# A change to a kernel

A Trainium2 kernel in raw Bass. Each change is traced through the code before it is run; then its result is given, and at the end why.

## The inputs

From the reference program:

~~~python
D_MODEL = 1024
BATCH = 1
SEQ = 256
DEPTH = 2
CHUNK = 64
N_A_LAYERS = DEPTH // 2
N_B_LAYERS = DEPTH - N_A_LAYERS
EPS = 1e-6
MA_HEADS = 8
MA_QK = 64
MA_V = D_MODEL // MA_HEADS
MA_CONV = 4
MA_QK_COLS = 2 * MA_HEADS * MA_QK
MA_PROJ = MA_QK_COLS + 2 * D_MODEL + 2 * MA_HEADS
SB_HEADS = 16
SB_DIM = D_MODEL // SB_HEADS
SB_BLOCK = 128
PEER_HEADS = 8
PEER_NKEYS = 128
PEER_EXPERTS = PEER_NKEYS * PEER_NKEYS
PEER_QDIM = 256
PEER_TOPK = 16
PEER_BLOCK = 128
N_EVEN = (DEPTH + 1) // 2
N_ODD = DEPTH // 2
DIFF_HEADS = 4
DIFF_QK_DIM = 64
DIFF_V_DIM = 2 * DIFF_QK_DIM
ATTN_Q_BLOCK = 128
MOBA_HEADS = 4
MOBA_HEAD_DIM = 128
MOBA_BLOCK = 256
MOBA_TOPK = 3
MOBA_Q_CHUNK = 64
DIFF_QK_W = DIFF_HEADS * 2 * DIFF_QK_DIM
DIFF_V_W = DIFF_HEADS * DIFF_V_DIM
MOBA_W = MOBA_HEADS * MOBA_HEAD_DIM
HY_IN_W = 2 * DIFF_QK_W + DIFF_V_W + 3 * MOBA_W
HY_MIX_W = DIFF_V_W + MOBA_W
GLA_HEADS = 4
GLA_K_W = D_MODEL // 2
GLA_V_W = D_MODEL
GLA_DK = GLA_K_W // GLA_HEADS
LN_EPS = 1e-5
def setup_inputs(seed=0):
    out = dict(first_inputs(seed))
    for name, value in second_inputs(seed + 1).items():
        if name != "x":
            out[name + "_2"] = value
    return out
def setup_inputs(seed=0):
    import zlib
    import numpy as np
    out = dict(_drawn_inputs(seed))
    spreads = {}
    factors = {'ada_b': 3.009,
     'norm_mix_g': 5.918,
     'norm_ffn_g': 4.028,
     'ma_hnorm_g': 7.322,
     'kv_ada_b': 8.0,
     'kv_norm_g': 7.892,
     'k_norm_g': 8.0,
     'sb_q_norm_g': 8.0,
     'diff_lambda_2': 2.998,
     'diff_subln_2': 30.19,
     'gla_b_gate_2': 8.0,
     'gla_norm_2': 26.594}
    for name, (base, spread) in spreads.items():
        noise = np.random.default_rng([zlib.crc32(name.encode()), seed]).standard_normal(out[name].shape)
        drawn = base * np.exp(spread * noise) if base else spread * noise
        out[name] = jnp.asarray(drawn.astype(out[name].dtype))
    for name, factor in factors.items():
        out[name] = (out[name] * factor).astype(out[name].dtype)
    return out
~~~

## The kernel

This version passes the check below. Parts that the changes do not touch are left out, as marked.

~~~python
import numpy as np
import concourse.bass as bass
from concourse import mybir
from concourse.alu_op_type import AluOpType as ALU
from contextlib import ExitStack
D = 1024
T = 256
TB = T // 128
RING = 4
SPLITS = 3
EPS = 1e-6
LN_EPS = 1e-5
ALPHA = 4.0 ** 0.25
# ... lines 14 to 20 stand in the diff
SPLIT_BEFORE, SPLIT_AT, SPLIT_TILES = {}, {}, []
N_TILES = 0
for _name, _n in TILES:
    FIRST[_name] = N_TILES
# ... lines 25 to 32 left out
def build(nc, io, out):
# ... lines 34 to 40 left out
    with ctx:
        def sem(name):
            return ctx.enter_context(nc.semaphore(name))
# ... lines 44 to 47 left out
        ident = sbuf("ident", [128, 128])
        iota = sbuf("iota", [128, 128])
        stat = sbuf("stat", [128, 256])
# ... lines 51 to 61 left out
        rows = arena[:, 8 * T:8 * T + 3 * D].rearrange("p (r n) -> p r n", r=3)
        tok = arena[:, 8 * T + 3 * D:8 * T + 5 * D].rearrange("p (a n) -> p a n", a=TB)
        COMMON = 8 * T + 5 * D
        SHIFT, SCALE, GAIN = range(3)
# ... lines 66 to 81 left out
        class Chain:
            def __init__(self, eng, name):
                self.eng, self.sem, self.n = eng, sem(name), 0
            def __call__(self, *instructions):
# ... lines 86 to 88 left out
                self.eng.wait_ge(self.sem, self.n)
        after_dve = Chain(dve, "dve_step_done")
# ... lines 91 to 93 left out
        consts_in = sem("consts_in")
        x_in = sem("x_in")
        c_in = sem("c_in")
        bias_in = sem("bias_in")
        silu_c_ready = sem("silu_c_ready")
        mod_row_ready = sem("mod_row_ready")
# ... lines 100 to 106 stand in the diff
        src_ready = sem("src_ready")
        turned = sem("turned")
# ... lines 109 to 115 stand in the diff
        hidden_high = sem("hidden_high_ready")
        hidden_ready = sem("hidden_ready")
        gate_w_high = sem("gate_weight_high")
        gate_w_ready = sem("gate_weight_split")
        out_done = sem("out_done")
# ... lines 121 to 136 left out
        def rests_pool(t0, n):
            for t in range(t0, t0 + n):
                pool.wait_ge(high_ready, SPLIT_AT[t] + 1)
                w = split_w(t)
                pool.tensor_tensor(w[:, REST, :], ring[:, t % RING, :], w[:, HIGH, :].bitcast(fp32), ALU.subtract).then_inc(split_ready, 1)
# ... lines 142 to 151 left out
        def lin_cols(t, dst):
            pe.wait_ge(split_ready, SPLIT_AT[t] + 1)
            w = split_w(t)
            for c in range(8):
                mm = passes(dst, lambda part: w[:, part, c * 128:(c + 1) * 128], lambda part: hTsplit[:, part, c, :], c == 0, c == 7)
# ... lines 157 to 161 left out
        def gate_w_dve(n, src):
            dve.wait_ge(gate_w_high, n + 1)
            dve.tensor_tensor(gate_w(REST), src, gate_w(HIGH).bitcast(fp32), ALU.subtract).then_inc(gate_w_ready, 1)
        X_TURNS = {9: 4, 13: 5, 14: 6, 16: 7}
# ... lines 166 to 176 stand in the diff
                for q in range(4):
                    c = 4 * cg + q
                    mm = pe.transpose(ps[:, 4 + g, q * 128:(q + 1) * 128], src[:, tb, c * 128:(c + 1) * 128], ident[:])
                mm.then_inc(turned, 1)
        def turn_act(n, dst=hTsplit[:, HIGH]):
            for g in range(4):
                tb, cg = divmod(g, 2)
                act.wait_ge(turned, 4 * n + g + 1)
                act.activation(dst[:, 4 * cg:4 * cg + 4, tb * 128:(tb + 1) * 128],
                               ps[:, 4 + g, :].rearrange("p (q t) -> p q t", q=4), ACT.Copy).then_inc(turned_out, 1)
        def turn_rest_dve(n):
            for g in range(4):
                tb, cg = divmod(g, 2)
                part = lambda k: hTsplit[:, k, 4 * cg:4 * cg + 4, tb * 128:(tb + 1) * 128]
                dve.wait_ge(turned_out, 4 * n + g + 1)
                dve.tensor_tensor(part(REST), ps[:, 4 + g, :].rearrange("p (q t) -> p q t", q=4), part(HIGH).bitcast(fp32),
                                  ALU.subtract).then_inc(x_split_ready, 1)
# ... lines 194 to 197 left out
        ss = stat[:, 0:2]
        var = stat[:, 2:4]
        std = stat[:, 4:6]
        rstd = stat[:, 6:8]
        def std_act(k, n, src, dst):
# ... lines 203 to 222 stand in the diff
                dve.tensor_tensor(dst[:, tb], dst[:, tb], shift, ALU.add).then_inc(src_ready, 1)
        def gated_residual_dve(k, gate, tmp, done_tiles):
            dve.wait_ge(tiles_used, done_tiles)
            dve.wait_ge(gate_in, 16 * (k + 1))
# ... lines 227 to 256 stand in the diff
            pe.wait_ge(tile_full[t % RING], i * (16 * 16 // RING) + 16 * (t // RING + 1))
            for half in range(2):
# ... lines 259 to 261 left out
        def ada_row_pe(t0, bank, i=0):
            for c in range(8):
                ada_tile(t0 + c, c, bank, i)
        def ada_row_act(row, t0, bank, i=0):
            act.wait_ge(tiles_used, i * 16 + (t0 + 8))
            if row:
# ... lines 268 to 282 stand in the diff
                ada_row_pe(FIRST["ada_d"] + 8 * b, 2 * (b % 2), i)
            with pe.Fori(0, 2) as i:
# ... lines 285 to 287 left out
        def ada_d_act():
            with act.Fori(0, 2) as i:
                for b in range(2):
                    ada_row_act(6 + b, FIRST["ada_d"] + 8 * b, 2 * b, i)
            ada_row_act(10, FIRST["ada_d"] + 32, 0)
        def ada_pool(first_row, n_rows):
            with pool.Fori(0, n_rows) as i:
                pool.wait_ge(mod_row_ready, i + (first_row + 1))
                pool.dma_start(mods[bass.ds(i + first_row, 1), :], mod_row, accum_op=ALU.add).then_inc(mod_stored, 16)
        def load_rows(k):
            layer, second = divmod(k, 2)
            base = SHIFT_ROW[k]
            if k:
                pool.wait_ge(x_ready, k)
            for r in range(2):
                pool.wait_ge(mod_stored, 16 * (base + r + 1))
                pool.dma_start(rows[:, r, :], mods[base + r, :].partition_broadcast(128)).then_inc(rows_in, 16)
            gain = io["norm_ffn_g" if second else "norm_mix_g"]
            pool.dma_start(rows[:, GAIN, :], gain[layer, :].partition_broadcast(128)).then_inc(rows_in, 16)
        def load_gate(k, dst):
            row = GATE_ROW[k]
            pool.wait_ge(mod_stored, 16 * (row + 1))
            pool.dma_start(dst, mods[row, :].partition_broadcast(128)).then_inc(gate_in, 16)
# ... lines 311 to 313 left out
        def dense_pe(t0, n, before, jbefore):
# ... lines 315 to 332 left out
            def turn(i, first):
# ... lines 334 to 414 left out
        ml = Place()
# ... lines 416 to 434 left out
        def mlstm_pool():
# ... lines 436 to 438 left out
            for dst, src in ((ml_wg, io["ml_wg"]), (ml_bif, io["ml_bif"]), (ml_conv_w, io["ml_conv_w"]), (ml_mask, io["ml_mask"]),
                             (ml_sel, io["ml_sel"]), (ml_hnorm, io["ml_hnorm"].partition_broadcast(128))):
                pool.dma_start(dst, src).then_inc(ml_par, 16)
        def mlstm_pe():
# ... lines 443 to 469 left out
            def scores(h):
                c, p0 = h // 2, 64 * (h % 2)
                q, k = ml_qkT[p0:p0 + 64, c, :], ml_qkT[p0:p0 + 64, 4 + c, :]
                if h >= 2:
                    pe.wait_ge(ml_p_r, h - 1)
                pe.matmul(ps[:, 4 + h % 2, 0:T], k[:, 0:128], q, start=True, stop=True)
                pe.matmul(ps[:, 4 + h % 2, T:384], k[:, 128:T], q[:, 128:T], start=True, stop=True)
                pe.matmul(ps[:, 6 + h % 2, 0:T], ml_sel[:, h, :], ml_M, start=True, stop=True)
                pe.matmul(ps[:, 6 + h % 2, T:384], ml_sel[:, h, :], ml_M[:, 128:T], start=True, stop=True).then_inc(ml_sc, 1)
# ... lines 479 to 486 left out
            scores(0)
            for h in range(8):
                if h < 7:
                    scores(h + 1)
# ... lines 491 to 494 left out
            pe.wait_ge(mod_row_ready, 5)
# ... lines 496 to 501 stand in the diff
            highs_act(ML_T, 3)
            act.wait_ge(ml_fabs, 1)
            act.activation(ml_lnf, ml_lnf, ACT.Exp, scale=-1.0).then_inc(ml_exp, 1)
# ... lines 505 to 507 left out
            act.activation(ml_nm, ml_sum, ACT.Exp, scale=-1.0).then_inc(ml_nm_ready, 1)
# ... lines 509 to 532 left out
            def heads_out(h):
                act.wait_ge(ml_rd_r, h + 1)
                for tb in range(TB):
                    act.activation(ml_hh[:, tb, h, :], ps[:, 2 + h % 2, 129 * tb:129 * tb + 128], ACT.Copy,
                                   scale=ml_rd[:, h, tb:tb + 1]).then_inc(ml_hh_r, 1)
# ... lines 538 to 543 left out
            highs_act(FIRST["mlstm_out"], 3)
            std_act(1, 16, ml_stat[:, 1], ml_stat[:, 2])
# ... lines 546 to 554 stand in the diff
            dve.wait_ge(ml_gates, 1)
            dve.wait_ge(ml_par, 16 * 6)
            dve.wait_ge(ml_ones_set, 3)
            after_dve(dve.tensor_scalar(ml_i, ps[0:8, 6, 0:T], ml_bif[:, 0:1], None, ALU.add))
            after_dve(dve.tensor_scalar(ml_f, ps[0:8, 7, 0:T], ml_bif[:, 1:2], None, ALU.add))
            dve.scalar_tensor_tensor(out=ml_lnf, in0=ml_f, scalar=-1.0, in1=ml_f, op0=ALU.mult, op1=ALU.max).then_inc(ml_fabs, 1)
            dve.wait_ge(ml_ln, 1)
            after_dve(dve.scalar_tensor_tensor(out=ml_f, in0=ml_f, scalar=0.0, in1=ml_lnf, op0=ALU.min, op1=ALU.subtract))
            after_dve(dve.tensor_tensor_scan(ml_F, ml_one, ml_f, 0.0, ALU.mult, ALU.add))
            after_dve(dve.tensor_tensor(ml_u, ml_i, ml_F, ALU.subtract))
            after_dve(dve.tensor_tensor_scan(ml_M, ml_zero, ml_u, 0.0, ALU.add, ALU.max))
            dve.tensor_tensor(ml_sum, ml_F, ml_M, ALU.add).then_inc(ml_msum, 1)
            for c in range(8):
# ... lines 568 to 572 left out
                for tap in range(1, 4):
                    last = dve.scalar_tensor_tensor(out=y[:, tap:T], in0=raw[:, 0:T - tap], scalar=ml_conv_w[:, c, 3 - tap:4 - tap],
# ... lines 575 to 577 left out
                last.then_inc(ml_conv, 1)
            def arg(h):
                dve.wait_ge(ml_sc, h + 1)
                dve.tensor_tensor(ml_arg[:, h % 2], ps[:, 6 + h % 2, 0:384], ml_mask, ALU.add).then_inc(ml_arg_r, 1)
# ... lines 582 to 587 left out
            def rden(h):
# ... lines 589 to 594 left out
                dve.reciprocal(ml_rd[:, h], ml_rd[:, h]).then_inc(ml_rd_r, 1)
# ... lines 596 to 607 left out
            dve.tensor_scalar(ml_stat[:, 1], ml_stat[:, 0], 1.0 / 128, EPS, ALU.mult, ALU.add).then_inc(var_ready, 1)
# ... lines 609 to 613 left out
            dve.wait_ge(std_ready, 2)
# ... lines 615 to 640 left out
        def peer_pool(l):
            pool.wait_ge(x_ready, 2 * l + 1)
# ... lines 643 to 649 left out
        def onehots_pool(l):
            pool.wait_ge(pr_cols_out, 2 * (l + 1))
            def turn(i, first):
# ... lines 653 to 656 left out
                for a in range(1, 8, 2):
                    onehots_free(pool, l, a, i, first)
                    pool.tensor_tensor(stat[:, 112 + a:113 + a], iota[:, 0:1], iota[:, 0:1], ALU.add)
                    for k in range(2):
                        at = 2 * a + k
                        last = pool.tensor_scalar(pr_ohj[:, a % 4, k, :], iota[:], pr_turn_j[:, at:at + 1], None, ALU.is_equal)
# ... lines 663 to 669 left out
        def peer_pe(l, turn, tq, t0):
            if l == 0:
                ada_row_pe(FIRST["ada_c"], 4)
                pe.wait_ge(mod_row_ready, 6)
# ... lines 674 to 717 left out
            pe.wait_ge(mod_row_ready, 14 if l else 11)
            pe.wait_ge(pr_routed, 64 * (l + 1))
            dense_pe(t0, 128, SPLIT_BEFORE[f"peer{l}"], 128 * l)
        def peer_act(l, turn, k_sq, tq, t0):
# ... lines 722 to 751 left out
            with act.Fori(0, 16) as i:
                for a in range(4):
                    act.wait_ge(pr_built, i * 8 + (128 * l + 2 * a + 2))
                    act.activation(routing[:, bass.ds(i * 16 + 4 * a, 4), :], ps[:, 4 + a, :].rearrange("p (k j) -> p k j", k=4),
# ... lines 756 to 764 stand in the diff
                after_dve(*[f(tb) for tb in range(TB)])
            def top16(src, spare, val, idx):
# ... lines 767 to 771 left out
            for s in range(16):
                dve.wait_ge(pr_s_out, 16 * l + s + 1)
                top16(lambda tb: pr_s[:, s % 2, tb], lambda tb: pr_s2[:, tb], lambda tb: pr_val[:, tb, s], lambda tb: pr_idx[:, tb, s])
                dve.memset(stat[:, 253:254], 0.0).then_inc(pr_topped, 1)
# ... lines 776 to 785 left out
            dve.tensor_tensor(e, g, g[:, :, 0].unsqueeze(2).broadcast_to([128, 16, 16]), ALU.subtract).then_inc(pr_exp_in, 1)
# ... lines 787 to 804 left out
            def onehots(i, first):
                for a in range(8):
                    onehots_free(dve, l, a, i, first)
                    for k in range(2):
                        at = 2 * a + k
                        last = dve.tensor_scalar(pr_ohi[:, a % 4, k, :], iota[:], chosen(0, at, 1, i, first), chosen(2, at, 1, i, first),
                                                 ALU.is_equal, ALU.mult)
                    if a % 2 == 0:
                        last = dve.tensor_tensor(pr_ohj[:, a % 4], iota[:].unsqueeze(1).broadcast_to([128, 2, 128]),
                                                 chosen(1, 2 * a, 2, i, first).unsqueeze(2).broadcast_to([128, 2, 128]), ALU.is_equal)
                    last.then_inc(pr_onehots, 1)
# ... lines 816 to 826 left out
        sb_kvtok = sb(TB, D)
        sb_rows = sb(3, D)
# ... lines 829 to 835 left out
        (sb_par, sb_rows_in, sb_ev, sb_z, sb_az, sb_exp, sb_l, sb_lm_r, sb_cum, sb_ca_r, sb_a_r, sb_pv, sb_o_r) = (sem("sb_" + s) for s in (
# ... lines 837 to 839 left out
        def sb_rows_pool():
            pool.wait_ge(x_ready, 2)
            for r in range(2):
                pool.dma_start(sb_rows[:, r, :], mods[KV_ROW + r, :].partition_broadcast(128)).then_inc(sb_rows_in, 16)
            pool.dma_start(sb_rows[:, 2, :], io["kv_norm_g"].partition_broadcast(128)).then_inc(sb_rows_in, 16)
        def sb_pool():
            for dst, src in ((sb_kg, io["k_norm_g"].partition_broadcast(128)), (sb_qg, io["sb_q_norm_g"].partition_broadcast(128)),
                             (sb_neg, io["sb_neg"]), (sb_bias, io["sb_bias"]), (sb_tri, io["sb_tri"]), (sb_one, io["ones"])):
                pool.dma_start(dst, src).then_inc(sb_par, 16)
        def sb_pe():
            ada_row_pe(FIRST["ada_e"], 4)
            pe.wait_ge(mod_row_ready, 12)
# ... lines 852 to 909 left out
        def sb_act():
# ... lines 911 to 915 left out
            def out_of_psum(dst, bank, used):
                act.wait_ge(tiles_used, used)
                for tb in range(TB):
                    act.activation(dst[:, tb], ps[:, bank + 2 * tb:bank + 2 * tb + 2, :].rearrange("p a b -> p (a b)"), ACT.Copy).then_inc(sb_ev, 1)
# ... lines 920 to 930 left out
            def softplus(heads):
# ... lines 932 to 936 left out
                for h in heads:
                    act.wait_ge(sb_az, h + 1)
                    act.activation(sb_abs[:, h % 2], sb_abs[:, h % 2], ACT.Exp, scale=-1.0).then_inc(sb_exp, 1)
# ... lines 940 to 956 left out
            for tb in range(TB):
                act.activation(sb_out[:, tb], ps[:, 4 + 2 * tb:6 + 2 * tb, :].rearrange("p a b -> p (a b)"), ACT.Copy).then_inc(src_ready, 1)
# ... lines 959 to 969 stand in the diff
            for n, (src, seen) in enumerate(((sb_k, 0), (sb_q, 4))):
                for tb in range(TB):
                    dve.wait_ge(sb_ev, seen + tb + 1)
                    after_dve(dve.tensor_tensor(sb_sq[:, tb], src[:, tb], src[:, tb], ALU.mult))
                    after_dve(dve.tensor_reduce(sb_stat[:, 0, 32 * n + 16 * tb:32 * n + 16 * tb + 16],
                                                sb_sq[:, tb].rearrange("p (h v) -> p h v", h=16), AX.X, ALU.add))
                if n == 0:
                    turn_rest_dve(4)
            dve.tensor_scalar(sb_stat[:, 1], sb_stat[:, 0], 1.0 / 64, EPS, ALU.mult, ALU.add).then_inc(var_ready, 1)
            dve.wait_ge(std_ready, 5)
            after_dve(dve.reciprocal(sb_stat[:, 3], sb_stat[:, 2]))
            for n, (src, gain) in enumerate(((sb_k, sb_kg), (sb_q, sb_qg))):
                for tb in range(TB):
# ... lines 983 to 985 left out
                    dve.tensor_tensor(v, v, gain.unsqueeze(1).broadcast_to([128, 16, 64]), ALU.mult).then_inc(src_ready, 1)
# ... lines 987 to 993 left out
            def log_part(h):
# ... lines 995 to 997 left out
                dve.scalar_tensor_tensor(out=sb_ca[:, h % 2], in0=ps[:, 2 + h % 2, 0:384], scalar=0.0, in1=sb_bias,
                                         op0=ALU.min, op1=ALU.add).then_inc(sb_ca_r, 1)
# ... lines 1000 to 1021 left out
        HY_T = FIRST["hy"]
# ... lines 1023 to 1025 left out
        def hy_pool():
            pool.wait_ge(x_ready, 4)
            for dst, src in ((hy_cd, io["cos_d"]), (hy_sd, io["sin_d"]), (hy_cm, io["cos_m"]), (hy_sm, io["sin_m"]), (hy_mask, io["hy_mask"]),
                             (hy_subln, io["diff_subln"].partition_broadcast(128)),
                             (hy_lam.rearrange("p a b -> p (a b)"), io["diff_lambda"].partition_broadcast(128))):
                pool.dma_start(dst, src).then_inc(hy_par, 16)
        def hy_pe():
# ... lines 1033 to 1042 left out
            def scores(u):
                kind, h, n = UNITS[u]
                for m in range(n):
                    i = MAP_AT[u, m]
                    bank = 2 * (u % 2) + m
                    if u >= 2:
                        pe.wait_ge(hy_nm_r, MAP_AT[u - 2, UNITS[u - 2][2] - 1] + 1)
                    if kind == "d":
                        q, k = hy_qkT[64 * m:64 * m + 64, h, :], hy_qkT[64 * m:64 * m + 64, 4 + h, :]
                    else:
                        q, k = hy_qkT[:, 8 + h, :], hy_qkT[:, 12 + h, :]
                    pe.matmul(ps[:, bank, 0:128], q[:, 0:128], k[:, 0:128], start=True, stop=True)
                    pe.matmul(ps[:, bank, 128:384], q[:, 128:T], k, start=True, stop=True).then_inc(hy_sc, 1)
            def turn(u):
# ... lines 1057 to 1063 left out
            def values(u):
# ... lines 1065 to 1069 left out
                v, w, o = hy_h[:, :, at:at + 128], hy_wT[:, u % 2], ps[:, 6 + u % 2, :]
                pe.matmul(o[:, 0:128], w[:, 0:128], v[:, 0], start=True, stop=True)
# ... lines 1072 to 1080 stand in the diff
            values(7)
            turn_pe(12, hy_o)
            turned_split(12)
            lin_rows(HY_T + 24, 0)
        def hy_act():
            highs_act(HY_T, 2)
            turn_act(9)
            highs_act(HY_T + 2, 1)
            for n in range(3):
                highs_act(HY_T + 8 * n + 3, 8 if n < 2 else 5)
                act.wait_ge(tiles_used, HY_T + 8 * n + 8)
# ... lines 1092 to 1098 left out
            def soft(u):
                kind, h, n = UNITS[u]
                scale = 64 ** -0.5 if kind == "d" else 128 ** -0.5
# ... lines 1102 to 1117 left out
            def outs(u):
# ... lines 1119 to 1122 left out
                for tb in range(TB):
                    scale = 1.0 if kind == "d" else hy_r[:, 2 * (u % 2), tb:tb + 1]
                    act.activation(hy_o[:, tb, at:at + 128], ps[:, 6 + u % 2, tb * 128:(tb + 1) * 128], ACT.Copy,
                                   scale=scale).then_inc(hy_o_r, 1)
# ... lines 1127 to 1134 left out
            outs(7)
            std_act(6, 8, hy_stat[:, 1], hy_stat[:, 2])
# ... lines 1137 to 1143 stand in the diff
            l4 = hy_lam.rearrange("p (a b) n -> p a b n", b=2)
            after_dve(dve.tensor_tensor(hy_lp, l4[:, :, 0, :], l4[:, :, 1, :], ALU.mult))
            dve.tensor_reduce(hy_l2[:, 0:2], hy_lp, AX.X, ALU.add).then_inc(hy_lam_in, 1)
            after_dve(dve.tensor_scalar(hy_subln, hy_subln, 1.0 - LAMBDA_INIT, None, ALU.mult))
            def rope(src, dst, cos, sin, n, half):
                v = src.rearrange("p (n a f) -> p n a f", n=n, a=2)
                o = dst.rearrange("p (n a f) -> p n a f", n=n, a=2)
# ... lines 1151 to 1158 left out
            for tb in range(TB):
                last = rope(hy_h[:, tb, 0:1024], hy_ropd[:, tb], hy_cd[:, tb], hy_sd[:, tb], 16, 32)
                last.then_inc(src_ready, 1)
                dve.wait_ge(src_ready, src_count(10) + tb + 1)
            dve.wait_ge(hy_ev, 6)
            for tb in range(TB):
                last = rope(hy_h[:, tb, 1536:2560], hy_ropm[:, tb], hy_cm[:, tb], hy_sm[:, tb], 8, 64)
                last.then_inc(src_ready, 1)
# ... lines 1167 to 1171 left out
            def maxima(u):
                kind, h, n = UNITS[u]
                scale = 64 ** -0.5 if kind == "d" else 128 ** -0.5
                for m in range(n):
# ... lines 1176 to 1181 left out
                    dve.tensor_scalar(hy_nm[:, b, 2:4], hy_nm[:, b, 0:2], -scale, None, ALU.mult).then_inc(hy_nm_r, 1)
            def weigh(u):
# ... lines 1184 to 1187 left out
                if kind == "m":
                    dve.memset(stat[:, 251:252], 0.0).then_inc(hy_w_r, 1)
                    dve.memset(stat[:, 250:251], 0.0).then_inc(hy_r_r, 1)
# ... lines 1191 to 1200 left out
                dve.memset(stat[:, 251:252], 0.0).then_inc(hy_w_r, 1)
                dve.memset(stat[:, 250:251], 0.0).then_inc(hy_r_r, 1)
# ... lines 1203 to 1208 left out
            for tb in range(TB):
                o = hy_o[:, tb, 0:512]
                after_dve(dve.tensor_tensor(hy_sq[:, tb], o, o, ALU.mult))
                after_dve(dve.tensor_reduce(hy_stat[:, 0, 4 * tb:4 * tb + 4], hy_sq[:, tb].rearrange("p (h v) -> p h v", h=4), AX.X, ALU.add))
            dve.tensor_scalar(hy_stat[:, 1], hy_stat[:, 0], 1.0 / 128, 1e-5, ALU.mult, ALU.add).then_inc(var_ready, 1)
            dve.wait_ge(std_ready, 7)
            after_dve(dve.reciprocal(hy_stat[:, 3], hy_stat[:, 2]))
            for tb in range(TB):
                o = hy_o[:, tb, 0:512].rearrange("p (h v) -> p h v", h=4)
# ... lines 1218 to 1224 stand in the diff
                pool.dma_start(dst[:, r, :], io[name][k // 2, :].partition_broadcast(128)).then_inc(rows_in, 16)
        def mlp_pe(n, turn):
# ... lines 1227 to 1240 stand in the diff
        gl_low = gl(T, parts=16)
        gl_q, gl_k, gl_b, gl_one = gl(4, T), gl(4, T), gl(4, T), gl(T)
# ... lines 1243 to 1247 left out
        gl_ln_rows = gl_qd[:, 0:2]
        gl_pd, gl_po = gl(2, T), gl(2, 128)
        gl_o = gl(TB, D)
        gl_stat = gl(4, TB * 4)
# ... lines 1252 to 1255 left out
        GL_T = FIRST["gla"]
        def gla_pool():
            pool.wait_ge(x_ready, 6)
            pool.memset(gl_one, 1.0).then_inc(gl_one_set, 1)
            for dst, src in ((gl_wl, io["gla_low"]), (gl_wu, io["gla_up"]), (gl_bg, io["gla_bg"]), (gl_mask, io["gla_mask"]),
                             (gl_norm, io["gla_norm"].partition_broadcast(128))):
                pool.dma_start(dst, src).then_inc(gl_par, 16)
        def gla_pe():
# ... lines 1264 to 1286 left out
            def scores(h):
                if h >= 1:
                    pe.wait_ge(gl_p_r, h)
                    pe.wait_ge(gl_off, h)
                for lvl in range(GLA_LEVELS):
                    for b in range(2):
                        at = 256 * (lvl % 2) + 128 * b
                        if lvl < GLA_LEVELS - 1:
                            k, q = head(lvl + 1, gl_kd, h, 128 * b), head(lvl + 1, gl_qd, h, 128 * b)
                        else:
                            k, q = gl_k[:, h, 128 * b:128 * b + 128], gl_q[:, h, 128 * b:128 * b + 128]
                        pe.matmul(ps[:, lvl // 2, at:at + 128], k, q, start=True, stop=True)
                pe.matmul(ps[:, 4, 0:128], head(0, gl_kd, h, 0), head(0, gl_qd, h, 128), start=True, stop=True).then_inc(gl_att, 1)
# ... lines 1300 to 1317 left out
        def gla_act():
# ... lines 1319 to 1325 left out
            for c in range(8):
                act.wait_ge(tiles_used, GL_T + c + 1)
                dst = gl_q[:, c, :] if c < 4 else gl_k[:, c - 4, :]
                act.activation(dst, ps[:, 4 + c % 2, 0:T], ACT.Copy, scale=128 ** -0.5 if c < 4 else 1.0).then_inc(gl_qk, 1)
                high_act(GL_T + c + 3)
                if c < 4:
                    act.wait_ge(gl_abs, c + 1)
                    act.activation(gl_l[:, c % 2], gl_l[:, c % 2], ACT.Exp, scale=-1.0).then_inc(gl_exp, 1)
                    act.wait_ge(gl_exp, c + 1)
                    act.activation(gl_l[:, c % 2], gl_l[:, c % 2], ACT.Ln, bias=1.0).then_inc(gl_ln, 1)
            for lvl in range(GLA_LEVELS):
# ... lines 1337 to 1340 left out
                act.activation(d, d, ACT.Exp, scale=-1.0).then_inc(gl_e, 1)
                high_act(GL_T + 11 + lvl)
            act.wait_ge(tiles_used, GL_T + 16)
# ... lines 1344 to 1346 left out
            act.wait_ge(tiles_used, GL_T + 24)
# ... lines 1348 to 1359 left out
            for h in range(4):
                if h < 3:
# ... lines 1362 to 1371 stand in the diff
            gate_w_dve(1, gl_wl)
            turn_rest_dve(14)
            def logits(h):
                dve.wait_ge(gl_gd, h + 1)
                after_dve(dve.tensor_scalar(gl_g[:, h % 2], ps[:, 7, 0:T], gl_bg[:, h:h + 1], None, ALU.add))
# ... lines 1377 to 1387 left out
            def differences(lvl):
# ... lines 1389 to 1393 left out
                dve.tensor_tensor(d, b, edge, ALU.subtract).then_inc(gl_dec, 1)
            def decayed(lvl):
# ... lines 1396 to 1399 left out
                dve.memset(stat[:, 249:250], 0.0).then_inc(gl_qk_r, 1)
# ... lines 1401 to 1406 left out
            for h in range(4):
# ... lines 1408 to 1413 left out
                dve.tensor_reduce(gl_pd[:, h % 2], gl_m.rearrange("p l t -> p t l"), AX.X, ALU.add).then_inc(gl_p_r, 1)
# ... lines 1415 to 1417 left out
            for tb in range(TB):
                after_dve(dve.tensor_tensor(sq[:, tb], gl_o[:, tb], gl_o[:, tb], ALU.mult))
                after_dve(dve.tensor_reduce(gl_stat[:, 0, 4 * tb:4 * tb + 4], sq[:, tb].rearrange("p (h v) -> p h v", h=4), AX.X, ALU.add))
            dve.tensor_scalar(gl_stat[:, 1], gl_stat[:, 0], 1.0 / 256, 1e-5, ALU.mult, ALU.add).then_inc(var_ready, 1)
            dve.wait_ge(gl_vr, 4)
            for tb in range(TB):
# ... lines 1424 to 1436 stand in the diff
            eng.dma_start(x[:], io["x"]).then_inc(x_in, 16)
            eng.dma_start(c_col, io["c"]).then_inc(c_in, 16)
            for s in range(RING):
                eng.dma_start(ring[:, s, :], io["stream"][s]).then_inc(tile_full[s], 16)
            for name, n in TILES:
                t0 = FIRST[name]
                free, before = (split_ready, SPLIT_BEFORE[name]) if name in SPLIT_BEFORE else (tiles_used, t0)
                with eng.Fori(0, n // RING - (name == TILES[-1][0])) as i:
# ... lines 1445 to 1453 stand in the diff
            eng.dma_start(ident[:], io["ident"]).then_inc(consts_in, 16)
            eng.dma_start(iota[:], io["iota"]).then_inc(consts_in, 16)
            mlstm_pool()
# ... lines 1457 to 1464 stand in the diff
            peer_pool(0)
            rests_pool(FIRST["peer0q"], 2)
            ada_pool(5, 1)
            rests_pool(FIRST["peer0q"] + 2, 14)
            ada_pool(6, 5)
# ... lines 1470 to 1493 left out
            rests_pool(GL_T, 24)
            eng.wait_ge(gl_att, 4)
            ln_pool(2, gl_ln_rows)
            rests_pool(GL_T + 24, 8)
            ln_pool(3, rows)
            eng.wait_ge(mod_stored, 16 * 14)
        @block.tensor
        def _(eng):
            eng.wait_ge(consts_in, 32)
# ... lines 1503 to 1509 stand in the diff
            peer_pe(1, 8, FIRST["peer1q"], FIRST["peer1"])
            hy_pe()
            mlp_pe(0, 13)
            gla_pe()
            mlp_pe(1, 16)
        @block.scalar
# ... lines 1516 to 1531 stand in the diff
            eng.wait_ge(x_in, 16)
            mlstm_dve()
            peer_dve(0, 2, FIRST["peer0"])
# ... lines 1535 to 1543 stand in the diff
def col_tiles(w):
    n = w.shape[1] // 128
    return w.reshape(8, 128, n, 128).transpose(2, 1, 0, 3).reshape(-1, 128, D)
# ... lines 1547 to 1582 left out
def lay_out(a):
    hy, gla = a["hy_w_in_2"][0], a["gla_w_in_2"][0]
    ml = a["ma_w_in"][0]
    ada0, ada1 = (row_tiles(w).reshape(6, 8, 128, D) for w in a["ada_w"])
    kv_ada = row_tiles(a["kv_ada_w"]).reshape(2, 8, 128, D)
# ... lines 1588 to 1595 stand in the diff
        row_tiles(hy), row_tiles(a["hy_w_out_2"][0]),
        dense_tiles(col_tiles(a["ffn_w1_2"][0]), a["ffn_w2_2"][0].reshape(32, 128, D)),
        col_tiles(gla[:, :D]), row_tiles(gla[:, D:3 * D]), row_tiles(a["gla_w_out_2"][0]),
        dense_tiles(col_tiles(a["ffn_w1_2"][1]), a["ffn_w2_2"][1].reshape(32, 128, D)),
# ... lines 1600 to 1618 left out
def kernel(**inputs):
# ... lines 1620 to 1623 left out
    io = {k: nc.dram_tensor("in_" + k, v.shape, mybir.dt.float32, kind="ExternalInput").ap() for k, v in arrays.items()}
# ... lines 1625 to 1628 left out
~~~

## The check

Each version is built for the chip and then run in the instruction-level simulator with its race detector on. The run must end, and the outputs must be finite and agree with the reference within bounds. A version can fail by a data race, a semaphore race, a deadlock, NaN or inf, wrong values, a read of memory that it has not written, or a refusal by the build. The simulator fills memory that was never written with NaN and refuses most reads of bytes that still belong to an earlier tile.

## Change 1, to the kernel above

~~~diff
--- before.py
+++ after.py
@@ -14,7 +14,7 @@
 HIDE = 1e30
 LAMBDA_INIT = 0.2
 GLA_LEVELS = 8
-TILES = [("ada_a", 16), ("mlstm", 24), ("ada_b", 24), ("mlstm_out", 8), ("ada_c", 8), ("peer0q", 16), ("ada_d", 40), ("peer0", 256),
+TILES = [("ada_a", 24), ("mlstm", 24), ("ada_b", 16), ("mlstm_out", 8), ("ada_c", 8), ("peer0q", 16), ("ada_d", 40), ("peer0", 256),
          ("ada_e", 8), ("sb", 16), ("ada_f", 8), ("sb_q", 8), ("sb_out", 8), ("peer1q", 16), ("ada_g", 8), ("peer1", 256),
          ("hy", 32), ("mlp0", 64), ("gla", 32), ("mlp1", 64)]
 FIRST = {}
@@ -100,7 +100,10 @@
         mod_stored = sem("mod_stored")
         rows_in = sem("rows_in")
         gate_in = sem("gate_in")
+        x_half = sem("x_first_half_ready")
         x_ready = sem("x_ready")
+        ln_var = sem("ln_var_ready")
+        ln_std = sem("ln_std_ready")
         squares_ready = sem("squares_ready")
         var_ready = sem("var_ready")
         std_ready = sem("std_ready")
@@ -109,7 +112,6 @@
         turned_out = sem("turned_out")
         high_ready = sem("weight_high_ready")
         split_ready = sem("weight_split_ready")
-        x_high_ready = sem("hT_high_ready")
         x_split_ready = sem("hT_split_ready")
         activated_ready = sem("activated_ready")
         product_ready = sem("product_ready")
@@ -166,11 +168,11 @@
         def src_count(n):
             return 2 * (n - sum(m < n for m in X_TURNS))
         def turn_pe(n, src):
-            if n in X_TURNS:
-                pe.wait_ge(x_ready, X_TURNS[n])
             for g in range(4):
                 tb, cg = divmod(g, 2)
-                if cg == 0 and n not in X_TURNS:
+                if cg == 0 and n in X_TURNS:
+                    pe.wait_ge(x_ready if tb else x_half, X_TURNS[n])
+                elif cg == 0:
                     pe.wait_ge(src_ready, src_count(n) + tb + 1)
                 if g == 0 and n >= 1:
                     pe.wait_ge(turned_out, 4 * n)
@@ -203,20 +205,22 @@
             act.wait_ge(var_ready, k + 1)
             act.activation(dst, src, ACT.Sqrt).then_inc(std_ready, 1)
         def rms_act(k, k_sq, junk):
-            if k:
-                act.wait_ge(x_ready, k)
-            else:
-                act.wait_ge(x_in, 16)
-            for tb in range(TB):
+            act.activation(stat[:, 8:9], ident[:, 0:1], ACT.Sqrt)
+            for tb in range(TB):
+                if k:
+                    act.wait_ge(x_ready if tb else x_half, k)
                 act.activation(junk[:, tb], x[:, tb], ACT.Square, accum_out=ss[:, tb:tb + 1]).then_inc(squares_ready, 1)
             std_act(k_sq, 2, var, std)
-        def rms_dve(k, k_sq):
+        def rms_dve(k, k_sq, arrived, count, scale, gain):
             dve.wait_ge(squares_ready, 2 * (k + 1))
             dve.tensor_scalar(var, ss, 1.0 / D, EPS, ALU.mult, ALU.add).then_inc(var_ready, 1)
+            dve.wait_ge(arrived, count)
+            scale_dve(scale, gain)
             dve.wait_ge(std_ready, k_sq + 1)
             after_dve(dve.reciprocal(rstd, std))
-        def modulate_dve(dst, shift, scale, gain):
+        def scale_dve(scale, gain):
             after_dve(dve.scalar_tensor_tensor(out=scale, in0=scale, scalar=1.0, in1=gain, op0=ALU.add, op1=ALU.mult))
+        def modulate_dve(dst, shift, scale):
             for tb in range(TB):
                 after_dve(dve.scalar_tensor_tensor(out=dst[:, tb], in0=x[:, tb], scalar=rstd[:, tb:tb + 1], in1=scale,
                                                    op0=ALU.mult, op1=ALU.mult))
@@ -227,30 +231,27 @@
             for tb in range(TB):
                 y = ps[:, 2 * tb:2 * tb + 2, :].rearrange("p a b -> p (a b)")
                 after_dve(dve.tensor_tensor(tmp[:, tb], y, gate, ALU.mult))
-                last = dve.tensor_tensor(x[:, tb], x[:, tb], tmp[:, tb], ALU.add)
-                if tb < TB - 1:
-                    after_dve(last)
-            last.then_inc(x_ready, 1)
-        def layer_norm_dve(k, k_sq, done_tiles, g, b):
+                dve.tensor_tensor(x[:, tb], x[:, tb], tmp[:, tb], ALU.add).then_inc(x_ready if tb else x_half, 1)
+        def ln_act(k):
+            for tb in range(TB):
+                act.wait_ge(ln_var, 2 * k + tb + 1)
+                act.activation(std[:, tb:tb + 1], var[:, tb:tb + 1], ACT.Sqrt).then_inc(ln_std, 1)
+        def layer_norm_dve(k, done_tiles, g, b):
             bn = stat[:, 16:40].rearrange("p (a b c) -> p a b c", a=2, b=2)
             agg = stat[:, 40:44].rearrange("p (a b) -> p a b", a=2)
+            dve.wait_ge(rows_in, 16 * (12 + 2 * (k + 1)))
             dve.wait_ge(tiles_used, done_tiles)
             for tb in range(TB):
                 y = ps[:, 2 * tb:2 * tb + 2, :].rearrange("p a b -> p (a b)")
                 after_dve(dve.scalar_tensor_tensor(out=x[:, tb], in0=x[:, tb], scalar=ALPHA, in1=y, op0=ALU.mult, op1=ALU.add))
                 after_dve(dve.bn_stats(bn[:, tb, 0, :], x[:, tb, 0:512]), dve.bn_stats(bn[:, tb, 1, :], x[:, tb, 512:1024]))
                 after_dve(dve.bn_aggr(agg[:, tb], bn[:, tb].rearrange("p a b -> p (a b)")))
-            dve.tensor_scalar(var, agg[:, :, 1], LN_EPS, None, ALU.add).then_inc(var_ready, 1)
-            dve.wait_ge(std_ready, k_sq + 1)
-            after_dve(dve.reciprocal(rstd, std))
-            dve.wait_ge(rows_in, 16 * (12 + 2 * (k + 1)))
-            for tb in range(TB):
-                after_dve(dve.tensor_scalar(x[:, tb], x[:, tb], agg[:, tb, 0:1], rstd[:, tb:tb + 1], ALU.subtract, ALU.mult))
-                after_dve(dve.tensor_tensor(x[:, tb], x[:, tb], g, ALU.mult))
-                last = dve.tensor_tensor(x[:, tb], x[:, tb], b, ALU.add)
-                if tb < TB - 1:
-                    after_dve(last)
-            last.then_inc(x_ready, 1)
+                dve.tensor_scalar(var[:, tb:tb + 1], agg[:, tb, 1:2], LN_EPS, None, ALU.add).then_inc(ln_var, 1)
+                after_dve(dve.scalar_tensor_tensor(out=x[:, tb], in0=x[:, tb], scalar=agg[:, tb, 0:1], in1=g, op0=ALU.subtract, op1=ALU.mult))
+                dve.wait_ge(ln_std, 2 * k + tb + 1)
+                after_dve(dve.reciprocal(rstd[:, tb:tb + 1], std[:, tb:tb + 1]))
+                dve.scalar_tensor_tensor(out=x[:, tb], in0=x[:, tb], scalar=rstd[:, tb:tb + 1], in1=b,
+                                         op0=ALU.mult, op1=ALU.add).then_inc(x_ready if tb else x_half, 1)
         c_col = stat[:, 64:72]
         silu_c = stat[:, 72:80]
         def ada_tile(t, c, bank, i=0):
@@ -268,15 +269,15 @@
                 act.wait_ge(mod_stored, i * 32 + 16 * row)
             act.activation(mod_row, ps[0:1, bank:bank + 2, :].rearrange("p a b -> p (a b)"), ACT.Copy).then_inc(mod_row_ready, 1)
         def ada_b_pe(h):
-            if h >= 6:
+            if h >= 4:
                 return
-            if h % 2 == 0 and h:
-                pe.wait_ge(mod_row_ready, 2 + h // 2)
+            if h == 2:
+                pe.wait_ge(mod_row_ready, 4)
             for n in range(4 * h, 4 * h + 4):
                 ada_tile(FIRST["ada_b"] + n, n % 8, 0)
         def ada_b_act(h):
-            if h < 6 and h % 2:
-                ada_row_act(2 + h // 2, FIRST["ada_b"] + 8 * (h // 2), 0)
+            if h < 4 and h % 2:
+                ada_row_act(3 + h // 2, FIRST["ada_b"] + 8 * (h // 2), 0)
         def ada_d_pe():
             def row(b, i):
                 pe.wait_ge(mod_row_ready, i * 2 + (5 + b))
@@ -496,6 +497,8 @@
             lin_rows(FIRST["mlstm_out"], 0)
         def mlstm_act():
             rms_act(0, 0, tok)
+            for r in range(3):
+                ada_row_act(r, FIRST["ada_a"] + 8 * r, 2 * r)
             act.wait_ge(ml_par, 16 * 6)
             gate_w_act(ml_wg)
             turn_act(0)
@@ -546,9 +549,8 @@
             turn_act(1)
             highs_act(FIRST["mlstm_out"] + 3, 5)
         def mlstm_dve():
-            rms_dve(0, 0)
-            dve.wait_ge(rows_in, 16 * 3)
-            modulate_dve(tok, rows[:, SHIFT], rows[:, SCALE], rows[:, GAIN])
+            rms_dve(0, 0, rows_in, 16 * 3, rows[:, SCALE], rows[:, GAIN])
+            modulate_dve(tok, rows[:, SHIFT], rows[:, SCALE])
             dve.wait_ge(ml_par, 16 * 6)
             gate_w_dve(0, ml_wg)
             turn_rest_dve(0)
@@ -756,9 +758,8 @@
                                    ACT.Copy).then_inc(pr_routed, 1)
             dense_act(t0, 128, SPLIT_BEFORE[f"peer{l}"], 128 * l, ACT.Gelu)
         def peer_dve(l, k_sq, t0):
-            rms_dve(2 * l + 1, k_sq)
-            dve.wait_ge(rows_in, 16 * (12 if l else 6))
-            modulate_dve(tok, rows[:, SHIFT], rows[:, SCALE], rows[:, GAIN])
+            rms_dve(2 * l + 1, k_sq, rows_in, 16 * (12 if l else 6), rows[:, SCALE], rows[:, GAIN])
+            modulate_dve(tok, rows[:, SHIFT], rows[:, SCALE])
             turn_rest_dve(8 if l else 2)
             dve.wait_ge(pr_par, 32 * (l + 1))
             def both(f):
@@ -959,11 +960,11 @@
             turn_act(7)
             highs_act(FIRST["sb_out"] + 3, 5)
         def sb_dve():
-            rms_dve(2, 3)
-            dve.wait_ge(sb_rows_in, 16 * 3)
-            modulate_dve(sb_kvtok, sb_rows[:, 0], sb_rows[:, 1], sb_rows[:, 2])
+            rms_dve(2, 3, sb_rows_in, 16 * 3, sb_rows[:, 1], sb_rows[:, 2])
+            modulate_dve(sb_kvtok, sb_rows[:, 0], sb_rows[:, 1])
             dve.wait_ge(rows_in, 16 * 9)
-            modulate_dve(tok, rows[:, SHIFT], rows[:, SCALE], rows[:, GAIN])
+            scale_dve(rows[:, SCALE], rows[:, GAIN])
+            modulate_dve(tok, rows[:, SHIFT], rows[:, SCALE])
             turn_rest_dve(3)
             dve.wait_ge(sb_par, 16 * 6)
             after_dve(dve.tensor_scalar(sb_qg, sb_qg, 0.125, None, ALU.mult))
@@ -1072,9 +1073,10 @@
                 pe.matmul(o[:, 128:T], w[:, 128:T], v[:, 0], start=True, stop=False)
                 pe.matmul(o[:, 128:T], w[:, T:384], v[:, 1], start=False, stop=True).then_inc(hy_pv, 1)
             scores(0)
+            scores(1)
             for u in range(8):
-                if u < 7:
-                    scores(u + 1)
+                if u < 6:
+                    scores(u + 2)
                 turn(u)
                 if u:
                     values(u - 1)
@@ -1137,7 +1139,7 @@
             highs_act(HY_T + 24, 3)
             turn_act(12)
             highs_act(HY_T + 27, 5)
-            std_act(7, 2, var, std)
+            ln_act(0)
         def hy_dve():
             turn_rest_dve(9)
             dve.wait_ge(hy_par, 16 * 7)
@@ -1218,7 +1220,7 @@
                 after_dve(dve.tensor_tensor(o, o, hy_stat[:, 3, 4 * tb:4 * tb + 4].unsqueeze(2).broadcast_to([128, 4, 128]), ALU.mult))
                 dve.tensor_tensor(o, o, hy_subln.unsqueeze(1).broadcast_to([128, 4, 128]), ALU.mult).then_inc(src_ready, 1)
             turn_rest_dve(12)
-            layer_norm_dve(0, 7, HY_T + 32, rows[:, 0], rows[:, 1])
+            layer_norm_dve(0, HY_T + 32, rows[:, 0], rows[:, 1])
         def ln_pool(k, dst):
             pool.wait_ge(x_ready, 4 + k)
             for r, name in enumerate(("ln_mix_g", "ln_mix_b") if k % 2 == 0 else ("ln_ffn_g", "ln_ffn_b")):
@@ -1227,14 +1229,14 @@
             turn_pe(turn, x)
             turned_split(turn)
             dense_pe(FIRST[f"mlp{n}"], 32, SPLIT_BEFORE[f"mlp{n}"], 256 + 32 * n)
-        def mlp_act(n, turn, k_sq):
+        def mlp_act(n, turn):
             turn_act(turn)
             dense_act(FIRST[f"mlp{n}"], 32, SPLIT_BEFORE[f"mlp{n}"], 256 + 32 * n, ACT.Relu)
-            std_act(k_sq, 2, var, std)
-        def mlp_dve(n, turn, k_sq):
+            ln_act(2 * n + 1)
+        def mlp_dve(n, turn):
             turn_rest_dve(turn)
             dense_dve(FIRST[f"mlp{n}"], 32, SPLIT_BEFORE[f"mlp{n}"], 256 + 32 * n, lambda j, i: activated[:, j % 3, :])
-            layer_norm_dve(2 * n + 1, k_sq, FIRST[f"mlp{n}"] + 64, rows[:, 0], rows[:, 1])
+            layer_norm_dve(2 * n + 1, FIRST[f"mlp{n}"] + 64, rows[:, 0], rows[:, 1])
         gl = Place(8 * T, ARENA)
         gl_wl, gl_wu, gl_bg = gl(8, 16), gl(512, parts=16), gl(4)
         gl_mask, gl_norm = gl(GLA_LEVELS, 128), gl(256)
@@ -1362,10 +1364,10 @@
                     off(h + 1)
                 outs(h)
             highs_act(GL_T + 24, 3)
-            std_act(9, 8, gl_stat[:, 1], gl_stat[:, 2])
+            std_act(7, 8, gl_stat[:, 1], gl_stat[:, 2])
             turn_act(15)
             highs_act(GL_T + 27, 5)
-            std_act(10, 2, var, std)
+            ln_act(2)
         def gla_dve():
             dve.wait_ge(gl_par, 16 * 5)
             dve.wait_ge(gl_one_set, 1)
@@ -1424,13 +1426,13 @@
                 r = gl_r[:, tb].rearrange("p (h v) -> p h v", h=4)
                 after_dve(dve.tensor_tensor(r, r, gl_norm.unsqueeze(1).broadcast_to([128, 4, 256]), ALU.mult))
                 after_dve(dve.tensor_tensor(gl_o[:, tb], gl_o[:, tb], gl_r[:, tb], ALU.mult))
-            dve.wait_ge(std_ready, 10)
+            dve.wait_ge(std_ready, 8)
             after_dve(dve.reciprocal(gl_stat[:, 3], gl_stat[:, 2]))
             for tb in range(TB):
                 o = gl_o[:, tb].rearrange("p (h v) -> p h v", h=4)
                 dve.tensor_tensor(o, o, gl_stat[:, 3, 4 * tb:4 * tb + 4].unsqueeze(2).broadcast_to([128, 4, 256]), ALU.mult).then_inc(src_ready, 1)
             turn_rest_dve(15)
-            layer_norm_dve(2, 10, GL_T + 32, gl_ln_rows[:, 0], gl_ln_rows[:, 1])
+            layer_norm_dve(2, GL_T + 32, gl_ln_rows[:, 0], gl_ln_rows[:, 1])
         block = ctx.enter_context(nc.Block())
         @block.sync
         def _(eng):
@@ -1445,9 +1447,10 @@
                     for s in range(RING):
                         eng.wait_ge(free, i * RING + (before + s + 1))
                         eng.dma_start(ring[:, s, :], io["stream"][bass.ds(i * RING + (t0 + RING + s), 1), :, :].rearrange("a p n -> p (a n)")).then_inc(tile_full[s], 16)
-            eng.wait_ge(x_ready, 8)
-            eng.dma_start(out.rearrange("b (a p) n -> p (b a) n", p=128), x[:]).then_inc(out_done, 16)
-            eng.wait_ge(out_done, 16)
+            for tb in range(TB):
+                eng.wait_ge(x_ready if tb else x_half, 8)
+                eng.dma_start(out.rearrange("b (a p) n -> p (b a) n", p=128)[:, tb], x[:, tb]).then_inc(out_done, 16)
+            eng.wait_ge(out_done, 16 * TB)
         @block.gpsimd
         def _(eng):
             eng.dma_start(mods, io["ada_bias"]).then_inc(bias_in, 16)
@@ -1457,8 +1460,9 @@
             eng.wait_ge(bias_in, 16)
             ada_pool(0, 2)
             load_rows(0)
+            ada_pool(2, 1)
             rests_pool(ML_T, 24)
-            ada_pool(2, 3)
+            ada_pool(3, 2)
             load_gate(0, ml_gate)
             rests_pool(FIRST["mlstm_out"], 8)
             load_rows(1)
@@ -1503,7 +1507,8 @@
             eng.wait_ge(silu_c_ready, 1)
             ada_row_pe(FIRST["ada_a"], 0)
             ada_row_pe(FIRST["ada_a"] + 8, 2)
-            eng.wait_ge(mod_row_ready, 2)
+            ada_row_pe(FIRST["ada_a"] + 16, 4)
+            eng.wait_ge(mod_row_ready, 3)
             mlstm_pe()
             peer_pe(0, 2, FIRST["peer0q"], FIRST["peer0"])
             sb_pe()
@@ -1516,16 +1521,16 @@
         def _(eng):
             eng.wait_ge(c_in, 16)
             eng.activation(silu_c, c_col, ACT.Silu).then_inc(silu_c_ready, 1)
-            ada_row_act(0, FIRST["ada_a"], 0)
-            ada_row_act(1, FIRST["ada_a"] + 8, 2)
+            eng.wait_ge(x_in, 16)
+            eng.wait_ge(consts_in, 32)
             mlstm_act()
             peer_act(0, 2, 2, FIRST["peer0q"], FIRST["peer0"])
             sb_act()
             peer_act(1, 8, 5, FIRST["peer1q"], FIRST["peer1"])
             hy_act()
-            mlp_act(0, 13, 8)
+            mlp_act(0, 13)
             gla_act()
-            mlp_act(1, 16, 11)
+            mlp_act(1, 16)
         @block.vector
         def _(eng):
             eng.wait_ge(consts_in, 32)
@@ -1535,9 +1540,9 @@
             sb_dve()
             peer_dve(1, 5, FIRST["peer1"])
             hy_dve()
-            mlp_dve(0, 13, 8)
+            mlp_dve(0, 13)
             gla_dve()
-            mlp_dve(1, 16, 11)
+            mlp_dve(1, 16)
 def row_tiles(w):
     n = w.shape[1] // D
     return w.reshape(8, 128, n, D).transpose(2, 0, 1, 3).reshape(-1, 128, D)
@@ -1588,8 +1593,8 @@
     mod_rows = np.concatenate([ada0, ada1[:2], kv_ada, ada1[2:]], 0).reshape(14 * 8, 128, D)
     bias0, bias1 = a["ada_b"].reshape(2, 6, D)
     parts = [
-        mod_rows[0:16],
-        col_tiles(ml[:, :D]), row_tiles(ml[:, D:3 * D]), mod_rows[16:40], row_tiles(a["ma_w_out"][0]),
+        mod_rows[0:24],
+        col_tiles(ml[:, :D]), row_tiles(ml[:, D:3 * D]), mod_rows[24:40], row_tiles(a["ma_w_out"][0]),
         mod_rows[40:48], col_tiles(a["peer_w_q"][0]), mod_rows[48:88], peer_tiles(a["peer_u"][0], a["peer_v"][0]),
         mod_rows[88:96], row_tiles(a["kv_w"]), mod_rows[96:104], row_tiles(a["sb_w_q"][0]), row_tiles(a["sb_w_out"][0]),
         col_tiles(a["peer_w_q"][1]), mod_rows[104:112], peer_tiles(a["peer_u"][1], a["peer_v"][1]),
~~~

### Trace

1. Hunks in order.
- TILES: ada_a 16→24, ada_b 24→16.
- Semaphores x_half, ln_var and ln_std are added; x_high_ready goes.
- turn_pe: X_TURNS sources wait per half.
- rms_act: a Sqrt into stat[:, 8:9], and per-half waits. rms_dve takes the scale step.
- gated_residual_dve and layer_norm_dve: x_half/x_ready per half. ln_act is new.
- ada_b_pe and ada_b_act: two rows instead of three.
- mlstm_act: rows 0–2 after rms_act.
- Callers follow the new signatures.
- hy_pe: scores runs two units ahead.
- std_ready indices in gla: 9→7, 10 and 11 go.
- Output DMA in halves; pool ada_pool(2,1) and ada_pool(3,2); PE third ada row in bank 4; scalar block waits x_in and consts_in.
- lay_out slices.

2. Tiles. Rows 0–2 take tiles 0–23, mlstm starts at 24, ada_b holds rows 3 and 4, and mlstm_out still starts at 64. `mod_rows[0:24]` and `mod_rows[24:40]` match. 24/4 = 6 and 16/4 = 4 ring trips, whole numbers, and each t0 stays a multiple of RING. Stream order equals use order.

3. The start: can ACT stall before it makes the rows? ACT runs Silu, then squares, then `act.wait_ge(var_ready, k + 1)`. DVE increments var_ready before `dve.wait_ge(arrived, count)`, so ACT passes to rows 0, 1 and 2. The PE needs only consts_in, silu_c_ready and tiles for banks 0–1, 2–3 and 4–5. The stall does not occur.

4. mod_row is one buffer. Row 1 waits mod_stored 16, row 2 waits 32, and both come from ada_pool(0,2). load_rows(0) waits 16 and 32 as well; then ada_pool(2,1) waits mod_row_ready 3 and raises mod_stored to 48. Row 3 waits 48, and row 4 waits 64 from ada_pool(3,2). rests_pool(ML_T, 24) sits between, and its high_ready comes from ACT after row 2. load_gate(0) still follows the store of the rows up to 4.

5. Bank 4 then receives turn_pe(0). Has ACT read row 2 by then? `eng.wait_ge(mod_row_ready, 3)` stands before mlstm_pe. In ada_b, h=0,1 fill bank 0 for row 3, h=2 waits for 4 (row 3 evacuated), h=3 ends row 4, and the later `pe.wait_ge(mod_row_ready, 5)` fits.

6. stat[:, 8:9] lies between rstd 6:8 and bn 16:40; no printed line uses it. ident is read by ACT after the added consts_in wait of 32, and x after x_in. Sqrt of 0 and 1 is finite.

7. Half signals. Residuals 0–3 and norms 0–3 each raise x_half and x_ready once, to 8. X_TURNS 9:4, 13:5, 14:6, 16:7 agree. For g=0,1 x_half covers x[:, 0]; g=2 waits x_ready, and g=3 follows on the same queue. Does the early turn touch what DVE still reads? DVE's second half reads banks 2–3 while PE writes banks 4 and 5. Writes to hTsplit by turn_act come after x_half, itself after `dve.wait_ge(tiles_used, done_tiles)`, so the last matmuls that read hTsplit are over. No overlap appears.

8. rms_act writes junk[:, 0] after x_half while DVE may still read tmp[:, 1] and the gate. The residual calls and most rms_act calls are left out; the printed one passes tok, split by tb. With tok on both sides the halves are disjoint. Nothing printed shows a clash.

9. Pool waits x_ready only. The tb=0 add precedes the tb=1 add on the vector queue, which the Trainium skill describes as strict FIFO, with the next op starting after the pipe drains; the onehots loop also lets its last increment cover earlier writes. Removing `after_dve(last)` in the residual leaves disjoint tb slices; the add's input tmp still has its own after_dve.

10. Layer norm by hand, tb=0: x = ALPHA·x + y (waited), stats (waited), var column 0 → ln_var 2k+1, x = (x − mean)·g (waited), ln_std 2k+1, reciprocal (waited), x = x·rstd + b. This is algebraically the old result. tb=1 uses other columns. ln_act(0), 1, 2, 3 match norms 0 to 3 and the waits 2k+tb+1.

11. rows_in is now awaited before tiles_used. For k=2 the pool loads gl_ln_rows after gl_att 4 and before rests GL_T+24; neither needs the norm. ln_pool(3) needs x_ready 7, from norm 2. For k=0 and k=1 the pool call sites are left out, but the norm waited for the same count before raising x_ready in the old text too, so the pool could not have been waiting on that norm's output. No cycle.

12. std_ready: rms 0; mlstm 1; peer 2; sb 3, 4; peer 5; hy 6; gla 7, then `dve.wait_ge(std_ready, 8)`. The var_ready sequence is the same eight. Consistent.

13. rms_dve's scale step is done once per row set: rows 48, then 96; sb_rows 48; then scale_dve on rows after 144. Each precedes its modulate_dve through after_dve. Formula unchanged.

14. hy scores. Old order: scores(u+1) after turn(u−1); new: scores(u+2) before turn(u). u=0: scores(2) overwrites banks 0 and 1 of unit 0. Its guard is `pe.wait_ge(hy_nm_r, MAP_AT[u - 2, UNITS[u - 2][2] - 1] + 1)`, i.e. unit 0's last maximum. Could the softmax of unit 0 still read those banks from PSUM? The lines of soft and the body of maxima are left out. The printed guard releases a bank at the maximum, which fits maxima adding hy_mask into SBUF first; if ACT read PSUM instead, this would race. The printed text shows no such read. Middle: u=3, scores(5) waits unit 3's maxima; last: u=5, scores(7) waits unit 5's.

15. Can that wait close a cycle? At trip u PE has issued turn(u−1) and values(u−2). maxima(u) needs scores(u), issued two trips earlier. The loops of DVE and ACT are left out, but no printed line makes maxima(u) need turn(u) or values(u−1). Turn and value outputs lie outside score banks 0–3 where printed (6 and 7).

16. Output: `[:, tb]` of the DRAM view is [128, 1024], as is x[:, tb]; waits are 8 on each semaphore, and out_done 32 equals 16·TB. Two semaphores net are added. Printed lines do not name x_high_ready any more.

17. No fault follows from printed lines. The riskiest access is scores(u+2) into the banks of unit u, closed by the hy_nm_r wait provided maxima is the last PSUM reader; next is junk[:, 0] after x_half. The forecast is a pass, with a race in the hy score banks as the main alternative.

Verdict before the run: it passes the check (chance of passing: 72 in 100).

### Result

The version passed the check.

## Why change 1 passed

A near version deadlocked:

~~~text
DeadlockException: Deadlock detected!
simulate(): machine quiescent with 7 timeline(s) still parked — deadlock:
  Core 0: PL waits for ACT, ACT waits for DVE, DVE waits for PL.
  The program has branches, so an instruction said to be still to come may never run.
  Core 0: PL is stuck at I-14684 (FusedRegOps, just before kernel.py:296): mod_row_ready (Sem112) is 0 and must be >= 1. ACT I-8416 (Activation, kernel.py:269) would add 1, but comes 1 instruction after I-8414, where ACT is stuck; 11 more instructions would add to it.
[cut]
~~~

From that version to this one:

~~~diff
--- before.py
+++ after.py
@@ -212,7 +212,8 @@
                 act.activation(junk[:, tb], x[:, tb], ACT.Square, accum_out=ss[:, tb:tb + 1]).then_inc(squares_ready, 1)
             std_act(k_sq, 2, var, std)
-        def rms_dve(k, k_sq, scale, gain):
+        def rms_dve(k, k_sq, arrived, count, scale, gain):
             dve.wait_ge(squares_ready, 2 * (k + 1))
             dve.tensor_scalar(var, ss, 1.0 / D, EPS, ALU.mult, ALU.add).then_inc(var_ready, 1)
+            dve.wait_ge(arrived, count)
             scale_dve(scale, gain)
             dve.wait_ge(std_ready, k_sq + 1)
@@ -549,6 +550,5 @@
             highs_act(FIRST["mlstm_out"] + 3, 5)
         def mlstm_dve():
-            dve.wait_ge(rows_in, 16 * 3)
-            rms_dve(0, 0, rows[:, SCALE], rows[:, GAIN])
+            rms_dve(0, 0, rows_in, 16 * 3, rows[:, SCALE], rows[:, GAIN])
             modulate_dve(tok, rows[:, SHIFT], rows[:, SCALE])
             dve.wait_ge(ml_par, 16 * 6)
@@ -759,6 +759,5 @@
             dense_act(t0, 128, SPLIT_BEFORE[f"peer{l}"], 128 * l, ACT.Gelu)
         def peer_dve(l, k_sq, t0):
-            dve.wait_ge(rows_in, 16 * (12 if l else 6))
-            rms_dve(2 * l + 1, k_sq, rows[:, SCALE], rows[:, GAIN])
+            rms_dve(2 * l + 1, k_sq, rows_in, 16 * (12 if l else 6), rows[:, SCALE], rows[:, GAIN])
             modulate_dve(tok, rows[:, SHIFT], rows[:, SCALE])
             turn_rest_dve(8 if l else 2)
@@ -962,6 +961,5 @@
             highs_act(FIRST["sb_out"] + 3, 5)
         def sb_dve():
-            dve.wait_ge(sb_rows_in, 16 * 3)
-            rms_dve(2, 3, sb_rows[:, 1], sb_rows[:, 2])
+            rms_dve(2, 3, sb_rows_in, 16 * 3, sb_rows[:, 1], sb_rows[:, 2])
             modulate_dve(sb_kvtok, sb_rows[:, 0], sb_rows[:, 1])
             dve.wait_ge(rows_in, 16 * 9)
~~~

ACT now runs `rms_act(0, 0, tok)` before the three `ada_row_act` calls in `mlstm_act`. Inside it `std_act` waits `var_ready`, which only DVE raises. The rows DVE needs start from ACT: `ada_row_act` raises `mod_row_ready`, Pool's `ada_pool(0, 2)` stores the rows, and `load_rows(0)` raises `rows_in`.

The order in `rms_dve` keeps this open: the `tensor_scalar` that increments `var_ready` stands before `dve.wait_ge(arrived, count)`. ACT therefore reaches the rows, Pool can load them, and DVE's wait for 48 can end.

The near version put `dve.wait_ge(rows_in, 16 * 3)` before `rms_dve`. Its message gives the ring: Pool waits for ACT, ACT for DVE, DVE for Pool, with `mod_row_ready` 0 where 1 is needed. ACT's stuck I-8414 is likely the `var_ready` wait, inferred from "ACT waits for DVE", since the printed part of the message does not name that semaphore. The peer and `sb_dve` moves were not reached by that run.

The deciding rule comes from the code and the message: a wait must not stand ahead of the increment on which, through other engines' in-order queues, its own producer depends.

On a chip. No chip run of this version is shown, and a pass in the simulator leaves that open.

The trace in hindsight. The forecast was right, and step 3 decided it: `var_ready` rises before the `arrived` wait, which is the very order the near version lacked.

One false step and two slips. Step 9 says of the vector queue, "with the next op starting after the pipe drains"; the Trainium skill adds that a next op that is not held starts earlier, and that the drain does not make a same-engine read-after-write safe. Step 1 counts index 11 among those in gla, but it was the argument of `mlp_act(1, 16, 11)` and `mlp_dve(1, 16, 11)`. Step 13's list leaves out the second peer layer, whose scale step waits for `rows_in` 192. The other counts checked hold.

Steps 8, 11, 14 and 15 rest partly on left-out lines: most `junk` arguments, the first `ln_pool` calls, the PSUM readers in `soft` and `maxima`, and the banks of `turn`. Step 14's "banks 0 and 1" also assumes two maps in unit 0. The pass settles these doubts for the simulator only.

To carry over. When one engine's work is moved ahead of the rows it produces for others, follow each wait in the moved work back through every engine, and check that the increment releasing that engine stands before the consumer's wait for those rows.
